# A change to a kernel

A Trainium2 kernel in raw Bass. Each change is traced through the code before it is run; then its result is given, and at the end why.

## The inputs

From the reference program:

~~~python
D_MODEL = 1024
BATCH = 1
SEQ = 256
DEPTH = 4
N_MIXERS = 3
FOX_HEADS = 16
FOX_HEAD_DIM = D_MODEL // FOX_HEADS
Q_BLOCK = 128
S5_GROUP = 16
S5_GROUPS = D_MODEL // S5_GROUP
S5_STATE = 64
SCAN_CHUNK = 128
POOL_WINDOWS = (2, 4, 8, 16)
POOL_GROUP = D_MODEL // len(POOL_WINDOWS)
D_FF = ((8 * D_MODEL + 3 * 256 - 1) // (3 * 256)) * 256
DN_ALPHA = (2.0 * DEPTH) ** 0.25
DN_BETA = (8.0 * DEPTH) ** -0.25
LN_EPS = 1e-5
N_FOX = (DEPTH + 2) // 3
N_S5 = (DEPTH + 1) // 3
N_POOL = DEPTH // 3
kernel_name = "fox_s5_pool_interleaved_deepnorm"
_drawn_inputs = setup_inputs
def setup_inputs(seed: int = 0) -> dict:
    key = jax.random.key(seed)
    ks = jax.random.split(key, 32)
    f32 = jnp.float32
    def nrm(k, shape, sc):
        return jax.random.normal(k, shape, f32) * sc
    d = D_MODEL
    a_im_base = math.pi * jnp.arange(S5_STATE, dtype=f32)
    return {
        "x": nrm(ks[0], (BATCH, SEQ, d), 1.0),
        "ln_g": 1.0 + nrm(ks[1], (DEPTH, 2, d), 0.02),
        "ln_b": nrm(ks[2], (DEPTH, 2, d), 0.02),
        "fox_w_qkv": nrm(ks[3], (N_FOX, d, 3 * d), d ** -0.5),
        "fox_w_f": nrm(ks[4], (N_FOX, d, FOX_HEADS), 0.1 * d ** -0.5),
        "fox_b_f": jax.random.uniform(ks[5], (N_FOX, FOX_HEADS), f32, 1.0, 6.0),
        "fox_w_o": nrm(ks[6], (N_FOX, d, d), DN_BETA * d ** -0.5),
        "s5_w_in": nrm(ks[7], (N_S5, d, d), d ** -0.5),
        "s5_a_re": -0.5 + nrm(ks[8], (N_S5, S5_GROUPS, S5_STATE), 0.01),
        "s5_a_im": a_im_base + nrm(ks[9], (N_S5, S5_GROUPS, S5_STATE), 0.01),
        "s5_log_dt": jax.random.uniform(ks[10], (N_S5, S5_GROUPS), f32, math.log(1e-3), math.log(1e-1)),
        "s5_b_re": nrm(ks[11], (N_S5, S5_GROUPS, S5_STATE, S5_GROUP), (2 * S5_GROUP) ** -0.5),
        "s5_b_im": nrm(ks[12], (N_S5, S5_GROUPS, S5_STATE, S5_GROUP), (2 * S5_GROUP) ** -0.5),
        "s5_c_re": nrm(ks[13], (N_S5, S5_GROUPS, S5_GROUP, S5_STATE), S5_STATE ** -0.5),
        "s5_c_im": nrm(ks[14], (N_S5, S5_GROUPS, S5_GROUP, S5_STATE), S5_STATE ** -0.5),
        "s5_d": nrm(ks[15], (N_S5, d), 1.0),
        "s5_w_glu": nrm(ks[16], (N_S5, d, 2 * d), DN_BETA * d ** -0.5),
        "s5_b_glu": nrm(ks[17], (N_S5, 2 * d), 0.02),
        "pool_w_in": nrm(ks[18], (N_POOL, d, d), d ** -0.5),
        "pool_w_grp": nrm(ks[19], (N_POOL, len(POOL_WINDOWS), POOL_GROUP, POOL_GROUP), POOL_GROUP ** -0.5),
        "pool_scale": 1.0 + nrm(ks[20], (N_POOL, d), 0.02),
        "pool_w_out": nrm(ks[21], (N_POOL, d, d), DN_BETA * d ** -0.5),
        "ffn_w1": nrm(ks[22], (DEPTH, d, D_FF), d ** -0.5),
        "ffn_w3": nrm(ks[23], (DEPTH, d, D_FF), d ** -0.5),
        "ffn_w2": nrm(ks[24], (DEPTH, D_FF, d), DN_BETA * D_FF ** -0.5),
    }
def setup_inputs(seed=0):
    import zlib
    import numpy as np
    out = dict(_drawn_inputs(seed))
    spreads = {}
    factors = {'fox_w_f': 37.087,
     's5_a_re': 64.0,
     's5_a_im': 64.0,
     's5_log_dt': 64.0,
     's5_b_re': 64.0,
     's5_b_im': 64.0,
     's5_c_re': 64.0,
     's5_c_im': 64.0,
     's5_b_glu': 28.294,
     'pool_scale': 76.324}
    for name, (base, spread) in spreads.items():
        noise = np.random.default_rng([zlib.crc32(name.encode()), seed]).standard_normal(out[name].shape)
        drawn = base * np.exp(spread * noise) if base else spread * noise
        out[name] = __import__('jax').numpy.asarray(drawn.astype(out[name].dtype))
    for name, factor in factors.items():
        out[name] = (out[name] * factor).astype(out[name].dtype)
    return out
~~~

## The kernel

This version passes the check below. Parts that the changes do not touch are left out, as marked.

~~~python
from contextlib import ExitStack
import numpy as np
import concourse.bass as bass
from concourse import mybir
F32 = mybir.dt.float32
F32R = mybir.dt.float32r
I32 = mybir.dt.int32
ALU = mybir.AluOpType
ACT = mybir.ActivationFunctionType
AX_X = mybir.AxisListType.X
P = 128
SEQ = 256
D = 1024
KC = D // P
TM = SEQ // P
HALF = 512
# ... lines 17 to 19 left out
HEADS, HD = 16, 64
PAIRS = HEADS // 2
GROUPS, GC, ST = 64, 16, 64
STEP = P // GC
NBLK = SEQ // STEP
# ... lines 25 to 28 left out
RAW = 6
SPL = 3
# ... lines 31 to 36 left out
C_ID = 0
# ... lines 38 to 45 left out
C_N = C_INV + 4 * 16
# ... lines 47 to 65 left out
def build(nc, t, layers=DEPTH, last_ffn=True):
    starts = []
    at = 0
# ... lines 69 to 71 left out
    n_tiles = at
    n_ln = 2 * layers
    with ExitStack() as ctx:
        def sb(name, shape, dt=F32):
            return ctx.enter_context(nc.sbuf_tensor(name, shape, dt))
        def sem(name):
            return ctx.enter_context(nc.semaphore(name))
        bank = [ctx.enter_context(nc.psum_tensor(f"bank{i}", [P, HALF], F32)) for i in range(8)]
        cst = sb("cst", [P, C_N])
        raw = sb("raw", [P, RAW, D])
        whi = sb("whi", [P, SPL, D], F32R)
        wlo = sb("wlo", [P, SPL, D], F32R)
        x_tm = sb("x_tm", [P, TM, D])
        with ExitStack() as inner:
            xhi = inner.enter_context(nc.sbuf_tensor("xhi", [P, KC, SEQ], F32R))
            xlo = inner.enter_context(nc.sbuf_tensor("xlo", [P, KC, SEQ], F32R))
# ... lines 88 to 95 stand in the diff
        std = sb("std", [P, TM, 1])
        rstd = sb("rstd", [P, TM, 1])
        nmr = sb("nmr", [P, 1])
        slot = [sb(f"slot{i}", [P, 2 * D]) for i in range(5)]
        smx = sb("smx", [P, 2, 8])
        wf = sb("wf", [P, 2, KC, HEADS])
        bf = sb("bf", [HEADS, 2])
        prm = sb("prm", [P, 3, GROUPS])
        dcol = sb("dcol", [P, 16])
        lam = sb("lam", [P, 2, STEP, GROUPS])
        pscale = sb("pscale", [P, KC])
        mag8 = sb("mag8", [P, GROUPS])
        turn = sb("turn", [P, GROUPS])
        def overlay(*specs):
            with ExitStack() as inner:
                return [inner.enter_context(nc.sbuf_tensor(n, s, d)) for n, s, d in specs]
        KQ = HD + HEADS
        ohi, olo = overlay(("ohi", [P, KC, SEQ], F32R), ("olo", [P, KC, SEQ], F32R))
        cosT, sinT = overlay(("cosT", [P, GROUPS, NBLK], F32), ("sinT", [P, GROUPS, NBLK], F32))
        sb("held", [P, 2 * KC * SEQ])
        qa, ka, vt, sc, pT, zg, ones = overlay(
            ("qa", [KQ, HEADS, SEQ], F32), ("ka", [KQ, HEADS, SEQ], F32), ("vt", [P, TM, D], F32),
# ... lines 118 to 127 stand in the diff
        raw_landed = [sem(f"raw_landed{i}") for i in range(RAW)]
        w_hi, w_lo, w_used = sem("w_hi"), sem("w_lo"), sem("w_used")
        small_landed = sem("small_landed")
        later_landed, x_landed, bglu_landed = sem("later_landed"), sem("x_landed"), sem("bglu_landed")
        ones_set = sem("ones_set")
        sub_done = sem("sub_done")
        var_ready, std_ready, rstd_ready = sem("var_ready"), sem("std_ready"), sem("rstd_ready")
        xn_ready = [sem("xn0_ready"), sem("xn1_ready")]
        xval_ready = [sem("xval_dve"), sem("xval_act")]
        xnT_ready, xhi_ready, xT_ready = sem("xnT_ready"), sem("xhi_ready"), sem("xT_ready")
        gb_landed, x_ready = sem("gb_landed"), sem("x_ready")
        silu_ready = sem("silu_ready")
        h_ready, hhi_ready, hlo_ready = sem("h_ready"), sem("hhi_ready"), sem("hlo_ready")
        dve_own, act_own, pool_own = sem("dve_own"), sem("act_own"), sem("pool_own")
        stored = sem("stored")
        gate_ps, gate_z, gate_l, ka_rows, qa_rows = sem("gate_ps"), sem("gate_z"), sem("gate_l"), sem("ka_rows"), sem("qa_rows")
        v_sb, q_sb, k_sb = sem("v_sb"), sem("q_sb"), sem("k_sb")
        s_ps, s_sb, e_sb, p_sb = sem("s_ps"), sem("s_sb"), sem("e_sb"), sem("p_sb")
        pT_ps, pT_sb, o_ps, ohi_sb, olo_sb = sem("pT_ps"), sem("pT_sb"), sem("o_ps"), sem("ohi_sb"), sem("olo_sb")
        prm_act, prm_dve = sem("prm_act"), sem("prm_dve")
        lam_ready, zz_ready, bc_scaled, b0_copied, turns = sem("lam_ready"), sem("zz_ready"), sem("bc_scaled"), sem("b0_copied"), sem("turns")
        wb_ps, bt_sb, bt_made, m_ps, m_sb, m_d, m_st, zero_st, tables = (
# ... lines 150 to 156 stand in the diff
        pads_zero = sem("pads_zero")
        pu_sb, pm_sb, phi_sb, plo_sb = sem("pu_sb"), sem("pm_sb"), sem("phi_sb"), sem("plo_sb")
        pg_ps, zhi_sb, zlo_sb = sem("pg_ps"), sem("zhi_sb"), sem("zlo_sb")
        ident = cst[:, C_ID:C_ID + P]
        sgn = cst[:, C_SGN:C_SGN + 1]
        nsgn = cst[:, C_NSGN:C_NSGN + 1]
        def g3(s, a=0, n=GROUPS, w=NBLK):
            return slot[s][:, a:a + n * w].rearrange("p (g n) -> p g n", g=n)
        u_tm = slot[0][:, :].rearrange("p (m d) -> p m d", m=TM)
# ... lines 166 to 178 stand in the diff
        FIRST = [(cst[:, :], t["consts"]), (ln_col[:, :, :, :], t["ln_col"]), (wf[:, :, :, :], t["wf"]), (bf[:, :], t["bf"]),
                 (prm[:, :, :], t["s5_prm"])]
        LATER = [(dcol[:, :], t["s5_dcol"]), (slot[1][:, :], t["s5_B"]), (slot[3][:, :], t["s5_C"]),
                 (pscale[:, :], t["pool_scale"])]
        ctx.enter_context(nc.allow_low_precision(reason="float32r halves of float32 values"))
        block = ctx.enter_context(nc.Block())
        @block.sync
        def _(sp):
            sp.dma_start(x_tm[:, :, :], t["x"].rearrange("(m p) d -> p m d", m=TM)).then_inc(x_landed, 16)
            for dst, src in FIRST:
                sp.dma_start(dst, src).then_inc(small_landed, 16)
            for c in range(RAW):
                sp.dma_start(raw[:, c, :], t["w"][c]).then_inc(raw_landed[c], 16)
# ... lines 192 to 218 stand in the diff
            if layers > 1:
                nc.gpsimd.memset(slot[2][:, 0:D], 0.0).then_inc(pool_own, 1)
                pool.wait_ge(pool_own, 1)
                for k in range(8):
                    pool.dma_start(t["toep"][:, k * D:(k + 1) * D], slot[2][:, 0:D]).then_inc(zero_st, 16)
                pool.wait_ge(zero_st, 16 * 8)
            own = [1 if layers > 1 else 0]
            def step(ins):
                own[0] += 1
                ins.then_inc(pool_own, 1)
                pool.wait_ge(pool_own, own[0])
# ... lines 230 to 238 left out
            def s5_parameters():
                G = GROUPS
# ... lines 241 to 324 left out
        def _(act):
            nxt = [0]
            own = [0]
            def step(ins):
                own[0] += 1
                ins.then_inc(act_own, 1)
                act.wait_ge(act_own, own[0])
# ... lines 332 to 336 left out
            def hi_to(c):
                while nxt[0] <= min(c, n_tiles - 1):
                    hi(nxt[0])
                    nxt[0] += 1
            def ln(n, ahead):
# ... lines 342 to 352 left out
                for b in range(4):
                    if b % 2:
                        act.wait_ge(xnT_ready, 4 * (n + 1) + b + 1)
                        for q in range(2):
                            cols = slice(q * SEQ, (q + 1) * SEQ)
# ... lines 358 to 408 left out
            def fox(l, f):
# ... lines 410 to 419 left out
                for j in range(2):
                    act.wait_ge(w_used, T0 + KC)
                    nc.scalar.copy(vt[:, 0, j * HALF:(j + 1) * HALF], bank[j][:, :]).then_inc(v_sb, 1)
                E1 = PAIRS * f
                E2 = HEADS * f
                for j in range(PAIRS + 2):
# ... lines 426 to 428 left out
                    if j < PAIRS:
                        act.wait_ge(w_used, tq + 1)
                        for s in range(2):
                            nc.scalar.copy(qa[0:HD, 2 * j + s, :], bank[4][s * HD:(s + 1) * HD, 0:SEQ]).then_inc(q_sb, 1)
                        hi_to(tq + 3)
                    if j >= 2:
                        for s in range(2):
# ... lines 436 to 438 left out
                            nc.scalar.copy(pT[:, s, :], bank[s][:, 0:3 * P]).then_inc(pT_sb, 1)
                    if 1 <= j <= PAIRS:
                        for s in range(2):
                            act.wait_ge(s_sb, E2 + 2 * (j - 1) + s + 1)
                            nc.scalar.activation(sc[:, s, 0:P], sc[:, s, 0:P], ACT.Exp, scale=0.125,
                                                 bias=smx[:, s, 2:3], accum_out=smx[:, s, 4:5])
                            nc.scalar.activation(sc[:, s, P:3 * P], sc[:, s, P:3 * P], ACT.Exp, scale=0.125,
                                                 bias=smx[:, s, 3:4], accum_out=smx[:, s, 5:6]).then_inc(e_sb, 1)
                    if j >= 2:
                        act.wait_ge(o_ps, E1 + j - 1)
                        nc.scalar.copy(ohi[:, j - 2, :], bank[2 + j % 2][:, 0:SEQ]).then_inc(ohi_sb, 1)
                for c in range(KC - 1):
# ... lines 451 to 485 stand in the diff
                    for m in range(TM):
                        if m == 0:
                            act.wait_ge(glu_ps, j + 1)
                        else:
                            act.wait_ge(w_used, T0 + KC + (j + 1) * KC)
                        nc.scalar.activation(slot[1][:, (2 * j + m) * HALF:(2 * j + m + 1) * HALF], bank[4 - 4 * j + 2 * m + 1][:, :], ACT.Sigmoid).then_inc(sig_sb, 1)
            def poolmix(l):
                T0 = starts[l]
                act.wait_ge(later_landed, 16 * len(LATER))
                act.wait_ge(pads_zero, 1)
                for c in range(KC):
                    hi_to(T0 + c + 2)
                    act.wait_ge(w_used, T0 + c + 1)
                    if c >= 2:
                        act.wait_ge(pm_sb, c - 1)
                    nc.scalar.copy(ub[c % 2][:, PADT:], bank[c % 2][:, 0:SEQ]).then_inc(pu_sb, 1)
                    if c >= 1:
                        act.wait_ge(pm_sb, c)
                        nc.scalar.copy(ohi[:, c - 1, :], slot[3][:, ((c - 1) % 2) * SEQ:((c - 1) % 2 + 1) * SEQ]).then_inc(phi_sb, 1)
                act.wait_ge(pm_sb, KC)
                nc.scalar.copy(ohi[:, KC - 1, :], slot[3][:, ((KC - 1) % 2) * SEQ:((KC - 1) % 2 + 1) * SEQ]).then_inc(phi_sb, 1)
                for c in range(2):
                    hi_to(T0 + KC + c + 2)
                    for e in range(4):
# ... lines 510 to 512 left out
                        else:
                            act.wait_ge(w_used, T0 + KC + c + 1)
                        nc.scalar.activation(xhi[:, q, :], bank[4 + q % 4][:, 0:SEQ], ACT.Copy, scale=pscale[:, q:q + 1]).then_inc(zhi_sb, 1)
# ... lines 516 to 540 left out
        def _(dve):
# ... lines 542 to 544 left out
            def step(ins):
                own[0] += 1
                ins.then_inc(dve_own, 1)
                dve.wait_ge(dve_own, own[0])
# ... lines 549 to 556 left out
            def lo_to(c):
                while nxt[0] <= min(c, n_tiles - 1):
                    lo(nxt[0])
                    nxt[0] += 1
            def residual(n, m, j, src):
                if n > 0 and j == 0:
                    dve.wait_ge(x_ready, TM * (n - 1) + m + 1)
                cols = slice(j * HALF, (j + 1) * HALF)
                step(V.scalar_tensor_tensor(res[:, m, cols], x_tm[:, m, cols], ALPHA, src, ALU.mult, ALU.add))
                return V.bn_stats(stats[:, m, j, :], res[:, m, cols])
            def x_affine(n, i):
                m, part = i // 2, i % 2
                if part == 0:
                    dve.wait_ge(gb_landed, 32 * (n + 1))
                    dve.wait_ge(xn_ready[m], n + 1)
                    mark(V.tensor_tensor(x_tm[:, m, :], res[:, m, :], gb[:, 0, :], ALU.mult))
                else:
                    marked()
                    V.tensor_tensor(x_tm[:, m, :], x_tm[:, m, :], gb[:, 1, :], ALU.add).then_inc(x_ready, 1)
# ... lines 576 to 578 left out
            def ln(n, ahead, last_tile=None, glu=None):
# ... lines 580 to 614 left out
                for b in (0, 2):
# ... lines 616 to 618 left out
                    else:
                        for q in range(2):
                            cols = slice(q * SEQ, (q + 1) * SEQ)
# ... lines 622 to 800 left out
            def s5_tables(i):
# ... lines 802 to 817 left out
                if i < 3 * blocks:
# ... lines 819 to 822 left out
                    if part == 2:
                        TT(BTs[:, gs, 0:7, :], BTs[:, gs, 0:7, :], tW, ALU.add).then_inc(bt_made, 1)
                else:
                    if part == 0:
                        if b * nb >= 48:
                            dve.wait_ge(turns, 1)
# ... lines 829 to 836 left out
                            mark(ins)
            def s5_diagonal():
                tD = slot[4][:, 0:SEQ].rearrange("p (g c) -> p g c", g=16)
                dve.wait_ge(tables, 1)
                mark(V.tensor_tensor(tD, dcol[:, :].unsqueeze(2).to_broadcast([P, 16, GC]),
                                     cst[:, C_ID16:C_ID16 + GC].unsqueeze(1).to_broadcast([P, 16, GC]), ALU.mult))
                dve.wait_ge(m_sb, 4)
                marked()
                mark(V.tensor_tensor(Msb[0][:, :, 0:GC], Msb[0][:, :, 0:GC], tD[:, 0:8, :], ALU.add))
                marked()
                V.tensor_tensor(Msb[1][:, :, 0:GC], Msb[1][:, :, 0:GC], tD[:, 8:16, :], ALU.add).then_inc(m_d, 1)
# ... lines 848 to 902 stand in the diff
                    step(V.tensor_tensor(slot[3][:, q], bank[4 - 4 * j + 2 * m][:, :], slot[1][:, q], ALU.mult))
                    return slot[3][:, q]
                for j in range(2):
                    for c in range(KC):
                        lo_to(min(T0 + KC + j * KC + c + 2, T0 + T_S5))
                    for m in range(TM):
                        if j == 0:
                            residual(n, m, 0, glu(m, 0))
                return glu
            def poolmix(l):
                T0 = starts[l]
# ... lines 914 to 955 left out
            for l in range(layers):
                kind = MIXERS[l]
                glu = None
# ... lines 959 to 961 left out
                elif kind == "s5":
                    glu = s5(l, n)
# ... lines 964 to 971 left out
        def _(pe):
            mm = nc.tensor.matmul
            def x_split(n, kc):
                if n is not None and kc % 2 == 0:
                    pe.wait_ge(xT_ready, 4 * n + kc // 2 + 1)
# ... lines 977 to 987 left out
            def tm(c, a_hi, a_lo, banks, first, last, done=None):
                s = c % SPL
                for m in range(TM):
                    cols = slice(m * P, (m + 1) * P)
                    for j in range(2):
                        mm(banks[2 * m + j][:, :], a_hi[:, cols], whi[:, s, j * HALF:(j + 1) * HALF], start=first, stop=False)
                    for j in range(2):
                        mm(banks[2 * m + j][:, :], a_hi[:, cols], wlo[:, s, j * HALF:(j + 1) * HALF], start=False, stop=False)
                    for j in range(2):
                        ins = mm(banks[2 * m + j][:, :], a_lo[:, cols], whi[:, s, j * HALF:(j + 1) * HALF], start=False, stop=last)
                    if done is not None:
                        done(m, ins)
                return ins
            def tm_end(acts, ready):
                ready(0)
                for i, b in ((0, 0), (0, 1), (1, 0), (1, 1), (0, 2), (1, 2), (0, 3), (1, 3)):
# ... lines 1004 to 1007 left out
                    cols, half = slice(m * P, (m + 1) * P), slice(b % 2 * HALF, (b % 2 + 1) * HALF)
# ... lines 1009 to 1015 left out
            def used(ins):
                ins.then_inc(w_used, 1)
# ... lines 1018 to 1088 left out
            def fox(l, f, n):
# ... lines 1090 to 1104 left out
                for j in range(PAIRS + 2):
# ... lines 1106 to 1127 left out
                    if 1 <= j <= PAIRS:
# ... lines 1129 to 1133 left out
                        for s in range(2):
# ... lines 1135 to 1138 left out
                            mm(bank[6 + s][:, P:3 * P], qa[:, h, P:SEQ], ka[:, h, :], start=True, stop=True).then_inc(s_ps, 1)
                    if j >= 2:
# ... lines 1141 to 1143 left out
                        for s in range(2):
                            h = 2 * (j - 2) + s
                            pe.wait_ge(pT_sb, E2 + h + 1)
                            dst = slice(s * HD, (s + 1) * HD)
                            mm(o[dst, 0:SEQ], vt[:, 0, h * HD:(h + 1) * HD], pT[:, s, 0:SEQ], start=True, stop=False)
                            ins = mm(o[dst, P:SEQ], vt[:, 1, h * HD:(h + 1) * HD], pT[:, s, SEQ:3 * P], start=False, stop=True)
                        ins.then_inc(o_ps, 1)
                T1 = T0 + KC + 2 * PAIRS
                pe.wait_ge(olo_sb, E1 + PAIRS)
                for c in range(KC - 2):
                    pe.wait_ge(w_lo, T1 + c + 1)
                    used(tm(T1 + c, ohi[:, c, :], olo[:, c, :], bank[0:4], c == 0, False))
                tm_end([(T1 + c, ohi[:, c, :], olo[:, c, :]) for c in (KC - 2, KC - 1)],
# ... lines 1157 to 1182 stand in the diff
                                                  cst[32 * j:32 * j + 32, C_ID + 32 * j:C_ID + 32 * j + 32])
                    ins.then_inc(uT_ps, 1)
# ... lines 1185 to 1269 stand in the diff
                    pe.wait_ge(w_lo, T0 + c + 1)
                    if c >= 2:
                        pe.wait_ge(pu_sb, c - 1)
                    ins = fm(T0 + c, bank[c % 2][:, 0:SEQ], xhi, xlo, n=n if c == 0 else None)
                    used(ins)
                T1 = T0 + KC
                for c in range(2):
                    pe.wait_ge(w_lo, T1 + c + 1)
                    for gl in range(2):
                        gi = 2 * c + gl
                        pe.wait_ge(plo_sb, 2 * gi + 2)
# ... lines 1281 to 1292 left out
                for c in range(KC - 2):
                    pe.wait_ge(w_lo, T2 + c + 1)
                    used(tm(T2 + c, xhi[:, c, :], xlo[:, c, :], bank[0:4], c == 0, False))
                tm_end([(T2 + c, xhi[:, c, :], xlo[:, c, :]) for c in (KC - 2, KC - 1)],
                       lambda i: pe.wait_ge(w_lo, T2 + KC - 2 + i + 1))
# ... lines 1298 to 1316 left out
def _pack(w):
    tiles = []
    def fm(a, c):
        tiles.append(a[:, c * P:(c + 1) * P].reshape(KC, P, P).transpose(1, 0, 2).reshape(P, D))
    def tm(a, kc):
        tiles.append(a[kc * P:(kc + 1) * P, :])
# ... lines 1323 to 1398 left out
~~~

## The check

Each version is built for the chip and then run in the instruction-level simulator with its race detector on. The run must end, and the outputs must be finite and agree with the reference within bounds. A version can fail by a data race, a semaphore race, a deadlock, NaN or inf, wrong values, a read of memory that it has not written, or a refusal by the build. The simulator fills memory that was never written with NaN and refuses most reads of bytes that still belong to an earlier tile.

## Change 1, to the kernel above

~~~diff
--- before.py
+++ after.py
@@ -88,8 +88,10 @@
         toepA = sb("toepA", [P, GROUPS // 2, P])
         silu = sb("silu", [P, SEQ])
         hval = sb("hval", [P, SEQ])
-        hhi = sb("hhi", [P, 2, SEQ], F32R)
-        hlo = sb("hlo", [P, 2, SEQ], F32R)
+        with ExitStack() as inner:
+            hhi = inner.enter_context(nc.sbuf_tensor("hhi", [P, 2, SEQ], F32R))
+            hlo = inner.enter_context(nc.sbuf_tensor("hlo", [P, 2, SEQ], F32R))
+        turn_sb = sb("turn_sb", [P, 2, HALF])
         ln_col = sb("ln_col", [P, 2, 2 * DEPTH, KC])
         stats = sb("stats", [P, TM, 2, 6])
         mv = sb("mv", [P, TM, 2])
@@ -118,10 +120,11 @@
             ("sc", [P, 2, 3 * P], F32), ("pT", [P, 2, 3 * P], F32), ("zg", [HEADS, 4, SEQ], F32), ("ones", [HEADS, SEQ], F32))
         BT = sb("BT", [P, GROUPS, P])
         CT = sb("CT", [P, GROUPS, STEP, GC])
-        ones_row = BT[0:1, 48, :]
-        bglu = BT[0:1, 32:48, :].rearrange("p g n -> p (g n)")
+        ones_row = prm[0:1, 0:2, :].rearrange("p a g -> p (a g)")
+        bglu = BT[0:1, 48:64, :].rearrange("p g n -> p (g n)")
+        dec = BT[:, 0:16, :].rearrange("p g n -> p (g n)")
         def toep_of(g):
-            return toepA[:, g, :] if g < GROUPS // 2 else BT[:, g - GROUPS // 2, :]
+            return toepA[:, g, :] if g < GROUPS // 2 else BT[:, g - GROUPS // 4, :]
         res = slot[0][:, :].rearrange("p (m d) -> p m d", m=TM)
         xval = slot[4][:, :].rearrange("p (b c) -> p b c", b=4)
         gb = slot[2][:, :].rearrange("p (k d) -> p k d", k=2)
@@ -150,7 +153,8 @@
             sem(n) for n in ("wb_ps", "bt_sb", "bt_made", "m_ps", "m_sb", "m_d", "m_st", "zero_st", "tables"))
         u_ps, ug0_sb, ug1_sb = sem("u_ps"), sem("ug0_sb"), sem("ug1_sb")
         tp_ld = [sem(f"tp_ld{j}") for j in range(4)]
-        u0_sb, u1_sb, u2_ld, uT_ps, uT_sb = sem("u0_sb"), sem("u1_sb"), sem("u2_ld"), sem("uT_ps"), sem("uT_sb")
+        u0_sb, u1_sb, uT_ps, uT_sb = sem("u0_sb"), sem("u1_sb"), sem("uT_ps"), sem("uT_sb")
+        u2_ld = [sem("u2_ld0"), sem("u2_ld1")]
         st_ps, st_sb, sw_ps, rot_sb, g_sb, gw_ps, hs_sb = (sem(n) for n in ("st_ps", "st_sb", "sw_ps", "rot_sb", "g_sb", "gw_ps", "hs_sb"))
         y_ps, y_sb, yT_ps, yhi_sb, ylo_sb = (sem(n) for n in ("y_ps", "y_sb", "yT_ps", "yhi_sb", "ylo_sb"))
         glu_ps, sig_sb = sem("glu_ps"), sem("sig_sb")
@@ -166,13 +170,16 @@
         U2 = slot[4][:, :].rearrange("p (s c) -> p s c", s=STEP)
         Msb = [slot[3][:, D:2 * D].rearrange("p (g n) -> p g n", g=8), lam[:, :, :, :].rearrange("p i d g -> p (i d g)").rearrange("p (g n) -> p g n", g=8)]
         U2s = slot[4][:, :].rearrange("p (s g c) -> p g s c", s=STEP, g=16)
-        Ug = slot[0][:, :].rearrange("p (g x) -> p g x", g=16)
-        Ugs = slot[0][:, :].rearrange("p (g s c) -> p g s c", g=16, s=STEP)
-        Ust, Ssb, rot = g3(2), g3(3), g3(4)
+        Ug = slot[1][:, :].rearrange("p (g x) -> p g x", g=16)
+        Ugs = slot[1][:, :].rearrange("p (g s c) -> p g s c", g=16, s=STEP)
+        Ust, Ssb, Hs = g3(2), g3(3), g3(1)
+        rotq, tmpq = turn_sb[:, 0, :], turn_sb[:, 1, :]
+        rot3, tmp3 = (v.rearrange("p (g n) -> p g n", g=16) for v in (rotq, tmpq))
         BA, BB = (slot[1][:, i * D:(i + 1) * D].rearrange("p (g c) -> p g c", g=GROUPS) for i in range(2))
         CA, CB = (slot[3][:, i * D:(i + 1) * D].rearrange("p (g c) -> p g c", g=GROUPS) for i in range(2))
-        ys2 = slot[3][:, :].rearrange("p (s d) -> p s d", s=STEP)
+        ys2 = slot[4][:, :].rearrange("p (s d) -> p s d", s=STEP)
         turn_t = CT[:, 48:64, :, :].rearrange("p (h g) s c -> p h (g s c)", h=2)
+        ybank = [bank[4], bank[5], bank[0], bank[1]]
         BTs = BT[:, :, :].rearrange("p g (s c) -> p g s c", s=STEP)
         PADT = 16
         ub = [slot[1][:, i * 272:(i + 1) * 272] for i in range(6)]
@@ -192,27 +199,36 @@
             for dst, src in LATER:
                 sp.dma_start(dst, src).then_inc(later_landed, 16)
             def toep_load(j):
-                dst = toepA[:, 16 * j:16 * j + 16, :] if j < 2 else BT[:, 16 * (j - 2):16 * (j - 2) + 16, :]
+                dst = toepA[:, 16 * j:16 * j + 16, :] if j < 2 else BT[:, 16 * (j - 1):16 * (j - 1) + 16, :]
                 sp.dma_start(dst, t["toep"][:, j * 2 * D:(j + 1) * 2 * D].rearrange("p (g n) -> p g n", g=16)).then_inc(tp_ld[j], 16)
-            def s5_moves(T0):
-                for h in range(2):
-                    sp.wait_ge(u1_sb, h + 1)
-                    for j in (2 * h, 2 * h + 1):
-                        sp.dma_start(U2[32 * j + 16:32 * j + 32, :, :], u_tm[:, 1, 256 * j:256 * j + 256]).then_inc(u2_ld, 16)
+            def u_moves(h):
+                sp.wait_ge(u1_sb, h + 1)
+                for j in (2 * h, 2 * h + 1):
+                    sp.dma_start(U2[32 * j + 16:32 * j + 32, :, :], u_tm[:, 1, 256 * j:256 * j + 256]).then_inc(u2_ld[h], 16)
+            def toep_moves(T0):
                 sp.wait_ge(m_st, 16 * 64)
                 sp.wait_ge(w_used, T0 + KC)
                 toep_load(0)
                 toep_load(1)
                 for j in (2, 3):
-                    sp.wait_ge(st_ps, j - 1)
+                    sp.wait_ge(st_ps, j)
                     toep_load(j)
                 sp.wait_ge(st_ps, 4)
                 sp.dma_start(bglu, t["b_glu"]).then_inc(bglu_landed, 16)
+            T1 = starts[1] if layers > 1 else n_tiles
             for c in range(RAW, n_tiles):
                 sp.wait_ge(w_lo, c - RAW + 1)
-                sp.dma_start(raw[:, c % RAW, :], t["w"][c]).then_inc(raw_landed[c % RAW], 16)
-                if layers > 1 and c == starts[1] + KC + RAW - 1:
-                    s5_moves(starts[1])
+                if T1 <= c < T1 + KC:
+                    h, k = (c - T1) // 4, T1 + 2 * ((c - T1) % 4)
+                    sp.dma_start(raw[:, c % RAW, :].rearrange("p (k d) -> p k d", k=2),
+                                 t["w"][k:k + 2, :, h * HALF:(h + 1) * HALF].rearrange("k p d -> p k d")).then_inc(raw_landed[c % RAW], 16)
+                else:
+                    sp.dma_start(raw[:, c % RAW, :], t["w"][c]).then_inc(raw_landed[c % RAW], 16)
+                if c == T1 + 4 + RAW:
+                    u_moves(0)
+                if c == T1 + KC + RAW - 1:
+                    u_moves(1)
+                    toep_moves(T1)
         @block.gpsimd
         def _(pool):
             pool.wait_ge(small_landed, 16 * len(FIRST))
@@ -451,35 +467,60 @@
                     hi_to(T0 + KC + 2 * PAIRS + c + 2)
             def s5(l):
                 T0 = starts[l]
-                for c in range(KC):
-                    hi_to(T0 + c + 2)
-                act.wait_ge(x_ready, TM * 2 * l)
-                for j in range(2):
-                    act.wait_ge(u_ps, 2 * j + 1)
-                    nc.scalar.copy(u_tm[:, 0, j * HALF:(j + 1) * HALF], bank[j][:, :]).then_inc(u0_sb, 1)
-                    act.wait_ge(u0_sb, j + 1)
-                    for i in (2 * j, 2 * j + 1):
-                        act.dma_start(U2[32 * i:32 * i + 16, :, :], u_tm[:, 0, 256 * i:256 * i + 256]).then_inc(u2_ld, 16)
-                hi_to(T0 + KC + 2)
-                act.wait_ge(u2_ld, 16 * 8)
-                nc.scalar.copy(Ugs[:, 0:8, :, :], U2s[:, 0:8, :, :]).then_inc(ug0_sb, 1)
-                nc.scalar.preload_act_table(ACT.Gelu_apprx_tanh)
-                for j in range(4):
+                def u_out(h):
+                    act.wait_ge(u_ps, h + 1)
+                    nc.scalar.copy(u_tm[:, 0, h * HALF:(h + 1) * HALF], bank[2 * h][:, :]).then_inc(u0_sb, 1)
+                    act.wait_ge(u0_sb, h + 1)
+                    for j in (2 * h, 2 * h + 1):
+                        act.dma_start(U2[32 * j:32 * j + 16, :, :], u_tm[:, 0, 256 * j:256 * j + 256]).then_inc(u2_ld[h], 16)
+                def u_grouped(h):
+                    act.wait_ge(u2_ld[h], 16 * 4)
+                    q = slice(64 * h, 64 * h + 64)
+                    nc.scalar.copy(Ugs[q, 0:8, :, :], U2s[q, 0:8, :, :]).then_inc(ug0_sb, 1)
+                def u_turned(j):
                     act.wait_ge(uT_ps, j + 1)
                     nc.scalar.copy(Ust[:, 16 * j:16 * j + 16, :], bank[4 + j][:, :].rearrange("p (g n) -> p g n", g=16)).then_inc(uT_sb, 1)
-                act.wait_ge(m_st, 16 * 64)
-                for j in range(4):
+                def states(j):
                     act.wait_ge(st_ps, j + 1)
                     nc.scalar.copy(Ssb[:, 16 * j:16 * j + 16, :], bank[j][:, :].rearrange("p (g n) -> p g n", g=16)).then_inc(st_sb, 1)
-                ys = slot[3][:, :].rearrange("p (s g c) -> p g s c", s=STEP, g=16)
-                for b in range(4):
+                ys = ys2.rearrange("p s (g c) -> p g s c", g=16)
+                def gelu(b):
                     act.wait_ge(y_ps, b + 1)
-                    nc.scalar.activation(ys[:, 4 * b:4 * b + 4, :, :], bank[b][:, :].rearrange("p (g s c) -> p g s c", g=4, s=STEP), ACT.Gelu_apprx_tanh).then_inc(y_sb, 1)
-                nc.scalar.preload_act_table(ACT.Sigmoid)
-                for b in range(4):
+                    nc.scalar.activation(ys[:, 4 * b:4 * b + 4, :, :], ybank[b][:, :].rearrange("p (g s c) -> p g s c", g=4, s=STEP), ACT.Gelu_apprx_tanh).then_inc(y_sb, 1)
+                def y_hi(b):
                     act.wait_ge(yT_ps, b + 1)
                     nc.scalar.copy(ohi[:, 2 * b:2 * b + 2, :].rearrange("p k (n s) -> p k n s", s=STEP),
-                                   bank[b][:, :].rearrange("p (k s n) -> p k n s", k=2, s=STEP)).then_inc(yhi_sb, 1)
+                                   ybank[b][:, :].rearrange("p (k s n) -> p k n s", k=2, s=STEP)).then_inc(yhi_sb, 1)
+                hi_to(T0 + 5)
+                act.wait_ge(x_ready, TM * 2 * l)
+                u_out(0)
+                hi_to(T0 + 7)
+                u_grouped(0)
+                hi_to(T0 + 8)
+                u_turned(0)
+                u_turned(1)
+                hi_to(T0 + 9)
+                u_out(1)
+                hi_to(T0 + 10)
+                nc.scalar.preload_act_table(ACT.Gelu_apprx_tanh)
+                states(0)
+                states(1)
+                u_grouped(1)
+                u_turned(2)
+                u_turned(3)
+                act.wait_ge(m_st, 16 * 64)
+                states(2)
+                states(3)
+                gelu(0)
+                gelu(1)
+                y_hi(0)
+                y_hi(1)
+                gelu(2)
+                gelu(3)
+                hi_to(T0 + KC + 4)
+                y_hi(2)
+                y_hi(3)
+                nc.scalar.preload_act_table(ACT.Sigmoid)
                 for j in range(2):
                     for c in range(KC):
                         hi_to(min(T0 + KC + j * KC + c + 2, T0 + T_S5))
@@ -848,55 +889,66 @@
             def s5(l, n):
                 T0 = starts[l]
                 G = GROUPS
-                for c in range(KC):
-                    lo_to(T0 + c + 2)
-                    if c < 4:
-                        x_affine(n - 1, c)
-                dve.wait_ge(x_ready, TM * 2 * l)
-                for j in range(2):
-                    if j == 0:
-                        dve.wait_ge(u_ps, 2)
-                    else:
-                        dve.wait_ge(w_used, T0 + KC)
-                    V.tensor_copy(u_tm[:, 1, j * HALF:(j + 1) * HALF], bank[2 + j][:, :]).then_inc(u1_sb, 1)
-                dve.wait_ge(m_ps, 4)
-                dec = g3(1)
-                step(V.tensor_copy(dec, mag8[:, :].unsqueeze(2).to_broadcast([P, G, NBLK])))
-                step(V.memset(dec[:, :, 0:1], 0.0))
-                lo_to(T0 + KC + 2)
-                dve.wait_ge(u2_ld, 16 * 8)
-                V.tensor_copy(Ugs[:, 8:16, :, :], U2s[:, 8:16, :, :]).then_inc(ug1_sb, 1)
-                tmp0 = g3(0)
-                Hs = g3(1)
+                def u_out(h):
+                    dve.wait_ge(w_used, T0 + 4 * h + 4)
+                    V.tensor_copy(u_tm[:, 1, h * HALF:(h + 1) * HALF], bank[2 * h + 1][:, :]).then_inc(u1_sb, 1)
+                def u_grouped(h):
+                    dve.wait_ge(u2_ld[h], 16 * 4)
+                    q = slice(64 * h, 64 * h + 64)
+                    V.tensor_copy(Ugs[q, 8:16, :, :], U2s[q, 8:16, :, :]).then_inc(ug1_sb, 1)
                 def turned(j):
                     q = slice(16 * j, 16 * j + 16)
                     c = slice(HALF * j, HALF * (j + 1))
                     dve.wait_ge(st_sb, j + 1)
-                    step(V.tensor_tensor(rot[:, q, :], Ssb[:, q, :], cosT[:, q, :], ALU.mult))
+                    step(V.tensor_tensor(rot3, Ssb[:, q, :], cosT[:, q, :], ALU.mult))
                     dve.wait_ge(sw_ps, j + 1)
-                    step(V.tensor_tensor(tmp0[:, q, :], bank[4 + j][:, :].rearrange("p (g n) -> p g n", g=16), sinT[:, q, :], ALU.mult))
-                    step(V.tensor_tensor(rot[:, q, :], rot[:, q, :], tmp0[:, q, :], ALU.subtract))
-                    V.tensor_tensor_scan(slot[3][:, c], slot[1][:, c], slot[4][:, c], 0.0, ALU.mult, ALU.add).then_inc(g_sb, 1)
+                    step(V.tensor_tensor(tmp3, bank[j][:, :].rearrange("p (g n) -> p g n", g=16), sinT[:, q, :], ALU.mult))
+                    step(V.tensor_tensor(rotq, rotq, tmpq, ALU.subtract))
+                    V.tensor_tensor_scan(slot[3][:, c], dec[:, c], rotq, 0.0, ALU.mult, ALU.add).then_inc(g_sb, 1)
+                    dve.wait_ge(g_sb, j + 1)
                 def turned_back(j):
                     q = slice(16 * j, 16 * j + 16)
-                    dve.wait_ge(g_sb, j + 1)
+                    dve.wait_ge(uT_ps, 4)
                     mark(V.memset(Hs[:, q, 0:1], 0.0))
-                    step(V.tensor_tensor(rot[:, q, :], Ssb[:, q, :], cosT[:, q, :], ALU.mult))
+                    step(V.tensor_tensor(rot3, Ssb[:, q, :], cosT[:, q, :], ALU.mult))
                     dve.wait_ge(gw_ps, j + 1)
-                    step(V.tensor_tensor(tmp0[:, q, :], bank[4 + j][:, :].rearrange("p (g n) -> p g n", g=16), sinT[:, q, :], ALU.mult))
-                    V.tensor_tensor(Hs[:, q, 1:NBLK], rot[:, q, 0:NBLK - 1], tmp0[:, q, 0:NBLK - 1], ALU.add).then_inc(hs_sb, 1)
-                turned(0)
-                for j in range(1, 4):
-                    turned(j)
-                    turned_back(j - 1)
-                turned_back(3)
-                dve.wait_ge(st_ps, 4)
-                V.memset(ones_row, 1.0).then_inc(ones_set, 1)
-                for b in range(4):
+                    step(V.tensor_tensor(tmp3, bank[j][:, :].rearrange("p (g n) -> p g n", g=16), sinT[:, q, :], ALU.mult))
+                    V.tensor_tensor(Hs[:, q, 1:NBLK], rot3[:, :, 0:NBLK - 1], tmp3[:, :, 0:NBLK - 1], ALU.add).then_inc(hs_sb, 1)
+                    dve.wait_ge(hs_sb, j + 1)
+                def y_lo(b):
                     dve.wait_ge(yhi_sb, b + 1)
                     V.tensor_tensor(olo[:, 2 * b:2 * b + 2, :].rearrange("p k (n s) -> p k n s", s=STEP),
-                                    bank[b][:, :].rearrange("p (k s n) -> p k n s", k=2, s=STEP),
+                                    ybank[b][:, :].rearrange("p (k s n) -> p k n s", k=2, s=STEP),
                                     ohi[:, 2 * b:2 * b + 2, :].rearrange("p k (n s) -> p k n s", s=STEP).bitcast(F32), ALU.subtract).then_inc(ylo_sb, 1)
+                for c in range(4):
+                    lo_to(T0 + c + 2)
+                    x_affine(n - 1, c)
+                dve.wait_ge(x_ready, TM * 2 * l)
+                u_out(0)
+                lo_to(T0 + 7)
+                u_grouped(0)
+                lo_to(T0 + 8)
+                u_out(1)
+                lo_to(T0 + 10)
+                V.memset(ones_row, 1.0).then_inc(ones_set, 1)
+                dve.wait_ge(st_ps, 1)
+                dec3 = dec.rearrange("p (g n) -> p g n", g=G)
+                step(V.tensor_copy(dec3, mag8[:, :].unsqueeze(2).to_broadcast([P, G, NBLK])))
+                step(V.memset(dec3[:, :, 0:1], 0.0))
+                u_grouped(1)
+                turned(0)
+                turned(1)
+                turned_back(0)
+                turned_back(1)
+                turned(2)
+                turned(3)
+                turned_back(2)
+                turned_back(3)
+                y_lo(0)
+                y_lo(1)
+                lo_to(T0 + KC + 4)
+                y_lo(2)
+                y_lo(3)
                 def glu(m, j):
                     dve.wait_ge(sig_sb, 2 * j + m + 1)
                     q = slice((2 * j + m) * HALF, (2 * j + m + 1) * HALF)
@@ -1157,26 +1209,22 @@
                        lambda i: pe.wait_ge(w_lo, T1 + KC - 2 + i + 1))
             def s5(l, n):
                 T0 = starts[l]
-                for c in range(KC - 2):
-                    pe.wait_ge(w_lo, T0 + c + 1)
-                    x_split(n, c)
-                    used(tm(T0 + c, xhi[:, c, :], xlo[:, c, :], bank[0:4], c == 0, False))
-                x_split(n, KC - 2)
-                pe.wait_ge(w_lo, T0 + KC)
-                for b in (0, 2, 1, 3):
-                    for c in (KC - 2, KC - 1):
-                        sl, cols, half = (T0 + c) % SPL, slice(b // 2 * P, (b // 2 + 1) * P), slice(b % 2 * HALF, (b % 2 + 1) * HALF)
-                        mm(bank[b][:, :], xhi[:, c, cols], whi[:, sl, half], start=False, stop=False)
-                        mm(bank[b][:, :], xhi[:, c, cols], wlo[:, sl, half], start=False, stop=False)
-                        ins = mm(bank[b][:, :], xlo[:, c, cols], whi[:, sl, half], start=False, stop=c == KC - 1)
-                        if b == 3:
-                            used(ins)
-                    if b != 3:
-                        ins.then_inc(u_ps, 1)
-                pe.wait_ge(turns, 1)
-                pe.wait_ge(ug0_sb, 1)
-                pe.wait_ge(ug1_sb, 1)
-                for j in range(4):
+                def u_tile(i):
+                    pe.wait_ge(w_lo, T0 + i + 1)
+                    h, s = i // 4, (T0 + i) % SPL
+                    ks = [(m, k) for k in range(2) for m in range(TM)] if i % 4 < 3 else [(m, k) for m in range(TM) for k in range(2)]
+                    for m, k in ks:
+                        kc = 2 * (i % 4) + k
+                        if h == 0 and m == 0:
+                            x_split(n, kc)
+                        cols, half, dst = slice(m * P, (m + 1) * P), slice(k * HALF, (k + 1) * HALF), bank[2 * h + m][:, :]
+                        mm(dst, xhi[:, kc, cols], whi[:, s, half], start=(kc == 0), stop=False)
+                        mm(dst, xhi[:, kc, cols], wlo[:, s, half], start=False, stop=False)
+                        ins = mm(dst, xlo[:, kc, cols], whi[:, s, half], start=False, stop=(kc == KC - 1))
+                        if (m, kc) == (0, KC - 1):
+                            ins.then_inc(u_ps, 1)
+                    used(ins)
+                def u_turned(j):
                     for g in range(16):
                         ins = nc.tensor.transpose(bank[4 + j][:, g * NBLK:(g + 1) * NBLK],
                                                   Ug[32 * j:32 * j + 32, g, :],
@@ -1185,85 +1233,100 @@
                 perm = cst[:, C_PERM:C_PERM + P]
                 def states(j):
                     pe.wait_ge(uT_sb, j + 1)
-                    pe.wait_ge(u0_sb, 2)
-                    pe.wait_ge(u1_sb, 2)
+                    if j % 2 == 0:
+                        pe.wait_ge(u0_sb, j // 2 + 1)
+                    else:
+                        pe.wait_ge(u1_sb, j // 2 + 1)
                     for g in range(16):
                         ins = mm(bank[j][:, g * NBLK:(g + 1) * NBLK], BT[:, 16 * j + g, :], Ust[:, 16 * j + g, :], start=True, stop=True)
                     ins.then_inc(st_ps, 1)
                 def swapped(j):
                     pe.wait_ge(st_sb, j + 1)
-                    mm(bank[4 + j][:, :], perm, slot[3][:, j * HALF:(j + 1) * HALF], start=True, stop=True).then_inc(sw_ps, 1)
+                    mm(bank[j][:, :], perm, slot[3][:, j * HALF:(j + 1) * HALF], start=True, stop=True).then_inc(sw_ps, 1)
                 def swapped_back(j):
                     pe.wait_ge(g_sb, j + 1)
-                    mm(bank[4 + j][:, :], perm, slot[3][:, j * HALF:(j + 1) * HALF], start=True, stop=True).then_inc(gw_ps, 1)
-                def y_at(g):
-                    j, b, q = g // 16, g % 16 // 4, g % 4
-                    return bank[b][32 * j:32 * j + 32, q * P:(q + 1) * P], (0, 32 * j)
-                def within(b):
-                    for q in range(4):
-                        for j in range(4):
-                            g = 16 * j + 4 * b + q
-                            dst, pos = y_at(g)
-                            mm(dst, Ust[:, g, :], toep_of(g), start=(q == 0), stop=False, tile_position=pos, skip_group_check=True)
+                    mm(bank[j][:, :], perm, slot[3][:, j * HALF:(j + 1) * HALF], start=True, stop=True).then_inc(gw_ps, 1)
+                def y_at(h, e, q):
+                    return [(32 * h + 8 * p + 4 * e + q, ybank[2 * h + e][32 * p:32 * p + 32, q * P:(q + 1) * P], (0, 32 * p)) for p in range(4)]
+                def within(h):
+                    for j in (2 * h, 2 * h + 1):
+                        pe.wait_ge(tp_ld[j], 16)
+                    for e in range(2):
+                        for q in range(4):
+                            for g, dst, pos in y_at(h, e, q):
+                                mm(dst, Ust[:, g, :], toep_of(g), start=(q == 0), stop=False, tile_position=pos, skip_group_check=True)
+                def across(h):
+                    pe.wait_ge(hs_sb, 2 * h + 2)
+                    for e in range(2):
+                        for q in range(4):
+                            for g, dst, pos in y_at(h, e, q):
+                                ins = mm(dst, Hs[:, g, :], CT[:, g, :, :].rearrange("p d c -> p (d c)"),
+                                         start=False, stop=True, tile_position=pos, skip_group_check=True)
+                        ins.then_inc(y_ps, 1)
+                def y_turned(h):
+                    pe.wait_ge(y_sb, 2 * h + 2)
+                    for s in range(STEP):
+                        for p in range(4):
+                            ins = nc.tensor.transpose(ybank[2 * h + p // 2][:, p % 2 * SEQ + s * NBLK:p % 2 * SEQ + (s + 1) * NBLK],
+                                                      ys2[32 * p:32 * p + 32, s, h * P:(h + 1) * P],
+                                                      cst[32 * p:32 * p + 32, C_ID + 32 * p:C_ID + 32 * p + 32])
+                            if s == STEP - 1 and p % 2 == 1:
+                                ins.then_inc(yT_ps, 1)
+                T1 = T0 + KC
+                def bias(j, first):
+                    for b in range(4):
+                        v = b % 2
+                        mm(bank[4 - 4 * j + b][:, :], ones_row, bglu[:, v * D + j * HALF:v * D + (j + 1) * HALF], start=first, stop=False)
+                def glu(j, c):
+                    pe.wait_ge(w_lo, T1 + j * KC + c + 1)
+                    def done(m, ins):
+                        if m == 0:
+                            ins.then_inc(glu_ps, 1)
+                    used(tm(T1 + j * KC + c, ohi[:, c, :], olo[:, c, :], bank[4 - 4 * j:8 - 4 * j], j == 0 and c == 0, c == KC - 1,
+                            done if c == KC - 1 else None))
+                for i in range(7):
+                    u_tile(i)
+                pe.wait_ge(ug0_sb, 1)
+                pe.wait_ge(ug1_sb, 1)
+                u_turned(0)
+                u_turned(1)
+                u_tile(7)
                 states(0)
                 states(1)
                 swapped(0)
+                swapped(1)
+                pe.wait_ge(ug0_sb, 2)
+                pe.wait_ge(ug1_sb, 2)
+                u_turned(2)
+                u_turned(3)
+                swapped_back(0)
                 states(2)
-                swapped(1)
+                swapped_back(1)
                 states(3)
                 swapped(2)
-                swapped_back(0)
+                within(0)
+                across(0)
                 swapped(3)
-                swapped_back(1)
-                pe.wait_ge(st_sb, 4)
-                for j in range(4):
-                    pe.wait_ge(tp_ld[j], 16)
-                within(0)
+                swapped_back(2)
+                y_turned(0)
+                swapped_back(3)
                 within(1)
-                swapped_back(2)
-                within(2)
-                within(3)
-                swapped_back(3)
-                pe.wait_ge(hs_sb, 4)
-                for b in range(4):
-                    for q in range(4):
-                        for j in range(4):
-                            g = 16 * j + 4 * b + q
-                            dst, pos = y_at(g)
-                            ins = mm(dst, slot[1][:, g * NBLK:(g + 1) * NBLK], CT[:, g, :, :].rearrange("p d c -> p (d c)"),
-                                     start=False, stop=True, tile_position=pos, skip_group_check=True)
-                    ins.then_inc(y_ps, 1)
-                def bias(j, b):
-                    v = b % 2
-                    mm(bank[4 - 4 * j + b][:, :], ones_row, bglu[:, v * D + j * HALF:v * D + (j + 1) * HALF], start=True, stop=False)
+                across(1)
+                pe.wait_ge(ylo_sb, 2)
+                glu(0, 0)
+                glu(0, 1)
+                y_turned(1)
+                glu(0, 2)
+                glu(0, 3)
                 pe.wait_ge(ones_set, 1)
                 pe.wait_ge(bglu_landed, 16)
-                for b in range(4):
-                    bias(0, b)
-                pe.wait_ge(y_sb, 4)
-                for h in range(2):
-                    for s in range(STEP):
-                        for j in range(4):
-                            ins = nc.tensor.transpose(bank[j][:, h * SEQ + s * NBLK:h * SEQ + (s + 1) * NBLK],
-                                                      ys2[32 * j:32 * j + 32, s, h * P:(h + 1) * P],
-                                                      cst[32 * j:32 * j + 32, C_ID + 32 * j:C_ID + 32 * j + 32])
-                            if h == 1 and s == STEP - 1:
-                                ins.then_inc(yT_ps, 1)
-                T1 = T0 + KC
-                for j in range(2):
-                    banks = bank[4 - 4 * j:8 - 4 * j]
-                    if j == 1:
-                        for b in range(4):
-                            bias(1, b)
-                    for c in range(KC):
-                        pe.wait_ge(w_lo, T1 + j * KC + c + 1)
-                        if j == 0 and c % 2 == 0:
-                            pe.wait_ge(ylo_sb, c // 2 + 1)
-                        def done(m, ins):
-                            if m == 0:
-                                ins.then_inc(glu_ps, 1)
-                        ins = tm(T1 + j * KC + c, ohi[:, c, :], olo[:, c, :], banks, False, c == KC - 1, done if c == KC - 1 else None)
-                        used(ins)
+                bias(0, False)
+                pe.wait_ge(ylo_sb, 4)
+                for c in range(4, KC):
+                    glu(0, c)
+                bias(1, True)
+                for c in range(KC):
+                    glu(1, c)
             def poolmix(l, n):
                 T0 = starts[l]
                 for c in range(KC):
~~~

### Trace

1. Hunks in order.
- `hhi`/`hlo` go into a released inner stack; `turn_sb` [P,2,512] follows them.
- `ones_row` moves to `prm`, `bglu` to BT 48:64, `dec` to BT 0:16, and Toeplitz groups 32..63 to BT 16:48.
- `u2_ld` becomes two semaphores.
- `Ug` moves to slot[1], `ys2` to slot[4], and `ybank` is banks 4, 5, 0, 1.
- SP: BT destinations and waits change, tiles T1..T1+7 are repacked, and the moves split into `u_moves` and `toep_moves`.
- ACT, DVE and PE: the s5 bodies are reordered. The `turns` wait (PE) and `m_ps` wait (DVE) go.

2. Space. `hhi` and `hlo` are 2·256·4 = 2048 bytes each, and `turn_sb` is 2·512·4 = 4096, so it exactly covers their released bytes. Its only writers and readers are DVE ops in `turned` and `turned_back`. These follow layer 0's FFN in the PE chain (`st_sb` comes from PE states) and precede layer 1's FFN through `hs_sb`, `across` and the GLU. No growth.

3. Weight repack. For h=0, c=T1 gives k=T1, so two K tiles with columns 0:512 are laid side by side; c=T1+7 gives h=1, k=T1+6. `u_tile(i)` uses `kc = 2 * (i % 4) + k`, `whi[:, s, half]` and `bank[2 * h + m]`. Tile 7 therefore reads kc 6 and 7 with output columns 512:1024. `u_out(h)` copies bank 2h into token tile 0 and bank 2h+1 into tile 1. Consistent.

4. Does splitting the projection break an accumulation? Each bank gets `start=(kc == 0)` once and stop at kc 7. `u_ps` fires at (m 0, kc 7), last for bank 2h. DVE waits `w_used` T0+4h+4 for bank 2h+1. The Trainium skill's PSUM page makes a first matmul clear its whole bank per quadrant, so separate banks keep the groups apart.

5. Could SP, ACT, DVE and PE lock each other? SP stops after issuing T1+10, whose wait is `w_lo` T1+5. DVE has done `lo_to(T0 + 5)` before `u_out(0)`, giving T1+6. `u1_sb` 1 needs PE tile 3, whose halves are ready. SP's next stop follows T1+13, needing `w_lo` T1+8; `lo_to(T0 + 7)` supplies it before `u_grouped(0)`. PE tile 7 waits behind `u_turned(0)`, which needs `ug0_sb` 1 and `ug1_sb` 1. Both come from `u2_ld[0]` at 64: two ACT DMAs and two SP DMAs. ACT's `hi_to(T0 + 8)` needs use count T0+6, and `hi_to(T0 + 9)` needs T0+7, which is tile 6, already issued before the transposes. `hi_to(T0 + 10)` follows `u_out(1)` and needs T0+8, from tile 7. No cycle here.

6. Second stage. PE: states 0,1; swapped 0,1; `u_turned` 2,3; back 0; states 2; back 1; states 3; swapped 2. ACT: states 0,1, `u_grouped(1)`, `u_turned` 2,3, states 2,3. DVE groups half 1, then turned 0,1, back 0,1. `swapped_back(0)` awaits `g_sb` 1, which needs `sw_ps` 1, already issued. SP's `toep_moves` needs `st_ps` up to 4, which no Toeplitz load gates, and `within(0)` needs only loads 0 and 1. Later, DVE's turned 2,3 then back 2,3 match swapped 3, back 2, `y_turned(0)`, back 3; `y_turned(0)` needs gelu 0,1, fed by `across(0)`. Clear.

7. GLU prefetch. SP is held at T1+13, and `lo_to(T0 + KC + 4)` reaches T0+12, so the raw tiles exist. lo(T0+12) needs use T0+10, which is `glu(0, 1)`; that needs `w_lo` T0+10, given by `lo_to(T0 + 10)`. `y_turned(1)` needs gelu 2,3, which precede ACT's `hi_to(T0 + KC + 4)`. Then `glu(0, 3)` finds T0+12 counted. Closed by those positions.

8. BT reuse. `dec` overwrites groups 0..15 after `st_ps` 1. Load 2 writes 16..31 after `st_ps` 2, load 3 writes 32..47 after 3, `bglu` writes 48..63 after 4. `toep_of(32)` is BT[16] and `toep_of(63)` is BT[47]. The four ranges are disjoint, and each released range was read by exactly that state product.

9. PSUM banks. states(0..3) wait `u0_sb` or `u1_sb` for the evacuation of their own bank. `swapped(j)` reuses bank j after `st_sb`; `swapped_back(j)` after `g_sb`, which follows DVE's read. `within(0)` takes banks 4,5 after `uT_sb` 2; `within(1)` takes 0,1 after `hs_sb` 2 closed DVE's reads there. GLU 0 starts on 4..7 after `ylo_sb` 2 and `uT_sb` 4. `bias(1, True)` takes 0..3 after `ylo_sb` 4 and `hs_sb` 4. In `y_turned`, `yT_ps` fires at s=7 with odd p, when that bank's transposes are all issued; PE matmuls complete in program order.

10. Does `y_hi(0)` destroy tables still in use? `ohi` shares bytes with `cosT`, and `olo` with `sinT` (8192 bytes each under `held`). `y_hi(0)` and `y_hi(1)` cover floats 0..1023 = groups 0..31, while turned 2,3 and back 2,3 read 32..63. The earlier groups were finished at `hs_sb` 2, which `across(0)` awaits. `y_hi(2)` follows `hs_sb` 4 by way of `across(1)`. Disjoint, despite the overlap of names.

11. Slots. `Ug` and `Hs` share slot[1]; `dve.wait_ge(uT_ps, 4)` precedes the first `Hs` write. `gelu` overwrites U2 in slot[4] after `ug0_sb` 2 and `ug1_sb` 2, which PE awaited. States 0,1 write slot[3] columns 0:1024 before the `m_st` wait, but `Msb[0]` is columns 1024:2048, and states 2,3 come after it. `rotq` and `tmpq` are reused serially, since `g_sb` and `hs_sb` are awaited by DVE itself.

12. Numbering. Group 32h+8p+4e+q lands in `ybank[2h+e]` quadrant p and, after gelu, at `ys2` column h·128+64e+16q. `y_turned` puts channel tile 4h+p at `ybank[2h+p//2]`, half p%2; `y_hi` stores it as 2b+k = 4h+p. Right. The bias joins mid-accumulation with start False in half 0, and starts half 1.

13. Removed waits. `turns`: the printed DVE table code waits it at `b * nb >= 48`, before this body, and PE waits `ug1_sb`. `m_ps`: `dec` is now gated by a later PE event. `prm` is memset on DVE late; its other readers, and whoever reloads `gb` into slot[2] over `Ust`, are in left-out lines, so that ordering is unsettled.

14. Forecast. No printed line leads to a fault. The riskiest access is `ohi` over `cosT`, closed by `pe.wait_ge(hs_sb, 2 * h + 2)`. The residue is the unseen `prm` and `gb` ordering. A pass is expected.

Verdict before the run: it passes the check (chance of passing: 77 in 100).

### Result

The version failed with a data race.

~~~text
PsumBankConflict: PSUM bank conflict (core 0): PE WRITE(bank4) and the earlier PE WRITE(bank4) both use PSUM bank 4, partitions 0-31, and nothing orders them: the earlier instruction is PE instruction #2552 and engine PE is only synchronized with PE instructions through #2549. PSUM collision: two Tensor Engine matmuls from different row tiles (stationary operands at SBUF partitions 0 and 32, tiling mode 32x128) write the same PSUM bank quadrant (partitions 0-127 and 0-127) without ordering. The PE array runs different row tiles of one tiling mode concurrently; on trn2 this is NRT error 1004 (PSUM_COLLISION) at 4 or more fp32 columns per matmul and silently wrong sums at 1-2 columns.
Prior Instruction I-8760 :  PE Matmult wait:S[y_sb]>=2 out=[dt.float32@bank4_set:[[512, 128], [1, 32]]] in=[dt.float32@cst_set:[[611, 32], [1, 32]], dt.float32@slot4_set:[[2048, 32], [1, 128]]] start_tensor_calc=True stop_tensor_calc=True is_transpose=True tile_size=(32, 128) tile_position=(0, 0) 
Current Instruction I-8761 :  PE Matmult out=[dt.float32@bank4_set+256:[[512, 128], [1, 32]]] in=[dt.float32@cst_set+19584:[[611, 32], [1, 32]], dt.float32@slot4_set+65536:[[2048, 32], [1, 128]]] start_tensor_calc=True stop_tensor_calc=True is_transpose=True tile_size=(32, 128) tile_position=(32, 0) 
~~~

## Trying a fix

The message pairs two transposes of `y_turned(0)`: I-8760 takes `slot4` partitions from 0 and writes `bank4` at column 0; I-8761 takes partitions from 32 and writes `bank4` at column 256. These are p = 0 and p = 1, row tiles 0 and 32. The change's destination `ybank[2 * h + p // 2]` puts both into one bank, with p = 2 and 3 sharing the next; before, `bank[j]` gave each row tile its own. Step 9 leaned on completion order, which does not keep different row tiles apart in a bank. A completion wait between them is needed: p = 0 and 2 for every s, then a wait, then p = 1 and 3. This keeps `ybank`, its readers and both counts of `yT_ps`, and mends h = 1 too.

~~~diff
--- before.py
+++ after.py
@@ -158,4 +158,5 @@
         st_ps, st_sb, sw_ps, rot_sb, g_sb, gw_ps, hs_sb = (sem(n) for n in ("st_ps", "st_sb", "sw_ps", "rot_sb", "g_sb", "gw_ps", "hs_sb"))
         y_ps, y_sb, yT_ps, yhi_sb, ylo_sb = (sem(n) for n in ("y_ps", "y_sb", "yT_ps", "yhi_sb", "ylo_sb"))
+        yT_half = sem("yT_half")
         glu_ps, sig_sb = sem("glu_ps"), sem("sig_sb")
         pads_zero = sem("pads_zero")
@@ -1266,11 +1267,14 @@
                 def y_turned(h):
                     pe.wait_ge(y_sb, 2 * h + 2)
-                    for s in range(STEP):
-                        for p in range(4):
-                            ins = nc.tensor.transpose(ybank[2 * h + p // 2][:, p % 2 * SEQ + s * NBLK:p % 2 * SEQ + (s + 1) * NBLK],
-                                                      ys2[32 * p:32 * p + 32, s, h * P:(h + 1) * P],
-                                                      cst[32 * p:32 * p + 32, C_ID + 32 * p:C_ID + 32 * p + 32])
-                            if s == STEP - 1 and p % 2 == 1:
-                                ins.then_inc(yT_ps, 1)
+                    for k in range(2):
+                        if k == 1:
+                            pe.wait_ge(yT_half, 2 * h + 2)
+                        for s in range(STEP):
+                            for p in (k, k + 2):
+                                ins = nc.tensor.transpose(ybank[2 * h + p // 2][:, k * SEQ + s * NBLK:k * SEQ + (s + 1) * NBLK],
+                                                          ys2[32 * p:32 * p + 32, s, h * P:(h + 1) * P],
+                                                          cst[32 * p:32 * p + 32, C_ID + 32 * p:C_ID + 32 * p + 32])
+                                if s == STEP - 1:
+                                    ins.then_inc(yT_ps if k == 1 else yT_half, 1)
                 T1 = T0 + KC
                 def bias(j, first):
~~~

Within one pass the two row tiles write different banks; between passes `yT_half` at 2h+2 means that both earlier tiles have completed. Its four increments come from PE instructions issued before their waits, so no deadlock follows. `yT_ps` still counts two per half, and every destination column is unchanged. One semaphore is added and no memory. The remaining risk is a later fault that this one hid, above all the unseen reload of `gb` over `Ust`. Chance of passing: 79 in 100.

The patched version passed the check.

The run confirms the cause: with the wait on `yT_half` the check passes, `prm` and `gb` orderings that the trace left open included; the patched version was not run on a chip. The patch cures the fault, since the wait separates the row tiles that share a bank. It also orders p = 0 before 3 and p = 2 before 1, pairs that lie in different banks and that the rule does not require to be ordered. The try called a completion wait needed, but it is not the only cure: a bank of its own for each row tile, as in the starting kernel, keeps them apart too. The mend for h = 1 was not tested alone.

## Why change 1 failed

The Trainium skill's PSUM page gives the rule: different row tiles may not access one PSUM bank at the same time, and software must order them. Disjoint columns do not help. The starting kernel was protected because its transposes wrote `bank[j]` for row tile j, one bank each.

The hazard is real on a chip as well: the page reports error 1004 measured at 4 or more fp32 columns per matmul, and these writes have 32. This kernel itself was not run on a chip.

The trace in hindsight. Step 9 went wrong. It cleared `y_turned` with "PE matmuls complete in program order". That supports the placing of the `yT_ps` increment, but not two row tiles in one bank.

Step 12 had the deciding address in hand, "`ybank[2h+p//2]`, half p%2". It tested that address only for channel order and called it right.

The printed diff was enough. The removed transposes wrote `bank[j]` for `ys2[32 * j:32 * j + 32, ...]`, and the new ones fold four row tiles into two banks. `u_turned` passes the same test, with its one row tile j always in `bank[4 + j]`. `within` and `across` pass too, since their positions `(0, 32 * p)` differ only in column tile.

Step 14's "No printed line leads to a fault" was false, since the printed transposes of `y_turned` do. It named `ohi` over `cosT` as the riskiest access. The patched version leaves that overlay as it was and passes.

To carry over. When a change repacks the destinations of PE instructions whose SBUF operands start at partitions 0, 32, 64 or 96, list the row tile and the PSUM bank of each. Two different row tiles of one tiling mode in one bank × quadrant need ordering, even in disjoint columns of one engine's queue.
